# A change to a kernel

A Trainium2 kernel in Tile. Each change is traced through the code before it is run; then its result is given, and at the end why.

## The inputs

From the reference program:

~~~python
D_MODEL = 1024
BATCH = 1
SEQ = 256
DEPTH = 2
EPS = 1e-6
D_FF = -(-8 * D_MODEL // (3 * 256)) * 256
POOL_WINDOWS = (2, 4, 8, 16)
POOL_WIDTH = D_MODEL // 2
POOL_GROUP = POOL_WIDTH // len(POOL_WINDOWS)
HGRN_HEADS = 4
HGRN_DK = 128
HGRN_DV = (D_MODEL // 2) // HGRN_HEADS
HGRN_CHUNK = 64
HGRN_KW = HGRN_HEADS * HGRN_DK
HGRN_VW = HGRN_HEADS * HGRN_DV
HYB_IN = POOL_WIDTH + 2 * HGRN_KW + 2 * HGRN_VW
HYB_OUT = POOL_WIDTH + HGRN_VW
DIL_GROUPS = ((128, 1), (512, 4), (2048, 16))
ATT_HEADS_PER_GROUP = 8
ATT_HEAD_DIM = 64
ATT_GROUP_WIDTH = ATT_HEADS_PER_GROUP * ATT_HEAD_DIM
N_ATT_HEADS = len(DIL_GROUPS) * ATT_HEADS_PER_GROUP
ATT_QKV = 3 * len(DIL_GROUPS) * ATT_GROUP_WIDTH
ATT_OUT = ATT_GROUP_WIDTH
REL_BUCKETS = 32
REL_MAX_DIST = 2048
N_HYB = (DEPTH + 1) // 2
N_ATT = DEPTH // 2
D_MIX = D_MODEL
FOX_HEADS = 8
FOX_HEAD_DIM = 64
FOX_WIDTH = FOX_HEADS * FOX_HEAD_DIM
Q_BLOCK = 128
S5_WIDTH = D_MIX - FOX_WIDTH
S5_GROUP = 16
S5_STATE = 64
def setup_inputs(seed=0):
    out = dict(first_inputs(seed))
    for name, value in second_inputs(seed + 1).items():
        if name != "x":
            out[name + "_2"] = value
    return out
def setup_inputs(seed=0):
    import zlib
    import numpy as np
    out = dict(_drawn_inputs(seed))
    spreads = {}
    factors = {'s5_a_re_2': 64.0,
     's5_a_im_2': 33.464,
     's5_log_dt_2': 41.136,
     's5_b_re_2': 40.496,
     's5_b_im_2': 38.424,
     's5_c_re_2': 51.176,
     's5_c_im_2': 43.112,
     's5_b_glu_2': 52.529,
     'mlstm_conv_b_2': 27.375,
     'mlstm_i_bias_2': 36.987,
     'moe_b_group_2': 22.079,
     'moe_b_expert_2': 26.955}
    for name, (base, spread) in spreads.items():
        noise = np.random.default_rng([zlib.crc32(name.encode()), seed]).standard_normal(out[name].shape)
        drawn = base * np.exp(spread * noise) if base else spread * noise
        out[name] = jnp.asarray(drawn.astype(out[name].dtype))
    for name, factor in factors.items():
        out[name] = (out[name] * factor).astype(out[name].dtype)
    return out
~~~

## The kernel

This version passes the check below. Parts that the changes do not touch are left out, as marked.

~~~python
import math
from contextlib import ExitStack
import numpy as np
import concourse.bass as bass
import concourse.tile as tile
from concourse import mybir
F32 = mybir.dt.float32
F32R = mybir.dt.float32r
BF = mybir.dt.bfloat16
U32 = mybir.dt.uint32
I32 = mybir.dt.int32
AF = mybir.ActivationFunctionType
# ... lines 13 to 23 left out
UNIT = 1024
# ... lines 25 to 73 left out
    P = np.zeros((128, 4, 3, 128), np.float32)
    for g, w in enumerate((2, 4, 8, 16)):
        for s0 in range(2):
# ... lines 77 to 95 left out
def pack(inputs):
    I = {k: _f32(v) for k, v in inputs.items()}
# ... lines 98 to 110 left out
        u.append(form_a(np.concatenate([a, b], axis=2).reshape(1024, 2 * D_FF)))
# ... lines 112 to 168 left out
    cw = I["mlstm_conv_w_2"][0].reshape(4, 2, 8, 128).transpose(3, 2, 1, 0)
# ... lines 170 to 190 left out
class K:
    def __init__(self, tc, a, out, ctx):
        self.tc, self.nc, self.a, self.out = tc, tc.nc, a, out
        nc = self.nc
        E = ctx.enter_context
        self.con = E(tc.tile_pool(name="con", bufs=1))
        self.rawp = E(tc.tile_pool(name="raw", bufs=6))
        self.spl = E(tc.tile_pool(name="spl", bufs=4))
        self.res = E(tc.tile_pool(name="res", bufs=1))
        self.sm = E(tc.tile_pool(name="sm", bufs=2))
        self.tmp = E(tc.tile_pool(name="tmp", bufs=2))
# ... lines 202 to 206 left out
        self.plan = []
        self.ready = []
# ... lines 209 to 212 left out
        self.ident = cm[:, 0:128]
# ... lines 214 to 220 left out
    def later(self):
        st = ExitStack()
# ... lines 223 to 225 left out
    def nm(self, s):
        self.n += 1
        return f"{s}_{self.n}"
    def raw(self, name, i):
        t = self.rawp.tile([128, UNIT], F32, tag="raw", name=self.nm("raw"))
# ... lines 231 to 247 left out
    AHEAD = 2
    def prepare(self):
        nc = self.nc
        name, i = self.plan.pop(0)
        r = self.raw(name, i)
        hi = self.spl.tile([128, UNIT], F32R, tag="whi", name=self.nm("whi"))
        lo = self.spl.tile([128, UNIT], F32R, tag="wlo", name=self.nm("wlo"))
        nc.scalar.copy(hi, r)
        e = nc.gpsimd if (name, i) in self.early else nc.vector
        e.tensor_tensor(lo, r, hi.bitcast(F32), op=ALU.subtract)
        self.ready.append(((name, i), hi, lo))
    def split(self, name, i):
        while self.plan and len(self.ready) <= self.AHEAD:
            self.prepare()
        key, hi, lo = self.ready.pop(0)
# ... lines 263 to 266 left out
    def plan_of(st):
        R = range
        if st == 0:
            return ([("hyb_fq", i) for i in R(8)] + [("hyb_uv", i) for i in R(8)] + [("hyb_g", i) for i in R(4)]
                    + [("hyb_out", i) for i in R(8)])
        if st in (1, 3):
            l = st // 2
            o = [[("ffn_in", l * 44 + 2 * j), ("ffn_in", l * 44 + 2 * j + 1), ("ffn_out", l * 22 + j - 1)] for j in R(22)]
            return o[0][:2] + sum(o[1:], []) + [("ffn_out", l * 22 + 21)]
        if st == 2:
            return [("att_v", i) for i in R(12)] + [("att_qk", i) for i in R(24)] + [("att_out", i) for i in R(4)]
        if st == 4:
            return ([("ev_u", i) for i in R(4)] + [("ev_v", i) for i in R(4)] + [("ev_qk", i) for i in R(8)]
                    + [("ev_out", i) for i in R(4)] + [("s5_glu", i) for i in R(2)]
                    + [("ev_out", i) for i in R(4, 8)])
        if st == 6:
            return ([("od_qk", i) for i in R(16)] + [("od_v", i) for i in R(8)] + [("od_o", i) for i in R(8)]
                    + [("od_out", i) for i in R(8)])
        return []
    def split_act(self, hi, lo, src, eng=None):
        nc = self.nc
        nc.scalar.copy(hi, src)
        (eng or nc.vector).tensor_tensor(lo, src, hi.bitcast(F32), op=ALU.subtract)
    def psw(self, name="pw"):
        return self.pw.tile([128, 512], F32, tag="w", name=self.nm(name))
    def pso(self, name="po"):
        return self.po.tile([128, 512], F32, tag="o", name=self.nm(name))
    def proj_b(self, act, name, u0, nk, ps):
        nc = self.nc
        hi, lo = act
        for kk in range(nk):
            wh, wl = self.split(name, u0 + kk)
            for k2 in range(2):
                k = kk * 2 + k2
                first = (k == 0)
# ... lines 302 to 308 left out
    def proj_a(self, act, name, u, o):
        nc = self.nc
        hi, lo = act
# ... lines 312 to 317 left out
    def proj_a2(self, act, name, u, ps=None):
# ... lines 319 to 332 left out
    def small_a(self, act, w, nm_):
        nc = self.nc
        hi, lo = act
        wh, wl = w
        ps = self.psw(nm_)
# ... lines 338 to 344 left out
    def act_tiles(self):
        hi = self.res.tile([128, 8, 256], F32R, tag="hTh", name=self.nm("hTh"))
        lo = self.res.tile([128, 8, 256], F32R, tag="hTl", name=self.nm("hTl"))
        return hi, lo
    def feat(self, act, t, src, r, s8):
        nc = self.nc
        hi, lo = act
# ... lines 352 to 355 left out
        for q in range(2):
# ... lines 357 to 368 left out
            ks = slice(q * 4, q * 4 + 4)
# ... lines 370 to 373 left out
    def rsqrt(self, vh):
        V = self.nc.vector
# ... lines 376 to 378 left out
        V.tensor_scalar(t.bitcast(I32), vh.bitcast(I32), 1, None, op0=ALU.logical_shift_right)
# ... lines 380 to 406 left out
    def first_norm(self, i):
        act = self.act_tiles()
        s8, ab, _ = self.mods[i]
        for t in range(2):
            r = self.rms_of(self.halves(self.x[t]))
            u = self.tmp.tile([128, D], F32, tag="big", name=self.nm("xa"), bufs=2)
# ... lines 413 to 415 left out
    def join(self, ps, i, nxt):
        nc = self.nc
        act = self.act_tiles()
        gp = self.mods[i][2]
        us, rs = [], []
        for t in range(2):
            u = self.tmp.tile([128, D], F32, tag="big", name=self.nm("pay"), bufs=2)
# ... lines 423 to 429 left out
        for t in range(2):
# ... lines 431 to 434 left out
            if nxt:
                s8, ab, _ = self.mods[i + 1]
# ... lines 437 to 458 left out
    def modulation(self, i, nbs=range(6)):
# ... lines 460 to 462 left out
        for nb in nbs:
# ... lines 464 to 483 left out
            if nb < 2:
                pt = self.psw("modt")
# ... lines 486 to 506 left out
    def ffn(self, act, l, hook=None):
        nc = self.nc
        ps = [[self.pso("fo") for n in range(2)] for t in range(2)]
        with self.tc.tile_pool(name=f"ff{l}", bufs=2) as P:
# ... lines 511 to 543 left out
    def out_proj(self, ps, yact, name, ks, nk):
        yh, yl = yact
        for k in ks:
            self.down(ps, (yh[:, k, :], yl[:, k, :]), name, k, k == 0, k == nk - 1)
    def y_tiles(self):
        yh = self.res.tile([128, 8, 256], F32R, tag="yh", name=self.nm("yh"))
        yl = self.res.tile([128, 8, 256], F32R, tag="yl", name=self.nm("yl"))
        return yh, yl
    def hybrid(self, act):
        nc, tc, a = self.nc, self.tc, self.a
        with tc.tile_pool(name="hy", bufs=1) as P:
            yact = self.y_tiles()
            yh, yl = yact
            M = P.tile([128, 9, 128], F32R, name="hM")
            for i0, i1 in ((0, 8), (8, 9)):
                Mr = self.rawp.tile([128, i1 - i0, 128], F32, tag="raw", name=self.nm("raw"))
# ... lines 560 to 590 left out
            for u in range(2):
# ... lines 592 to 602 left out
                for h in range(2):
                    c = slice(h * 256, h * 256 + 256)
                    hd = u * 2 + h
# ... lines 606 to 614 left out
                for t in range(2):
                    pt = self.psw("hlt")
# ... lines 617 to 627 left out
            def levels(t, g, hp):
# ... lines 629 to 631 left out
                for hh in range(2):
                    h = 2 * hp + hh
                    hs = slice(h * 128, (h + 1) * 128)
# ... lines 635 to 695 left out
            for g in range(4):
                gs = slice(g * 128, (g + 1) * 128)
# ... lines 698 to 715 left out
            for t in range(2):
                po = self.psw("ho")
                for h in range(4):
                    hs = slice(h * 128, (h + 1) * 128)
# ... lines 720 to 726 left out
                for h in range(4):
                    hs = slice(h * 128, (h + 1) * 128)
                    nc.scalar.activation(sq[:, hs], po[:, hs], AF.Square, accum_out=ssq[:, t, h:h + 1])
                r = self.rstd_of(ssq[:, t, :], 1.0 / 128, EPS)
                pt = self.psw("hot")
                for h in range(4):
                    hs = slice(h * 128, (h + 1) * 128)
# ... lines 734 to 752 left out
        ps = self.psw("arb")
# ... lines 754 to 758 left out
    def dilated(self, act):
        nc, tc, a = self.nc, self.tc, self.a
        with tc.tile_pool(name="at", bufs=1) as P:
            yact = self.y_tiles()
            yh, yl = yact
# ... lines 764 to 782 left out
            for pr in range(4):
# ... lines 784 to 794 left out
                for hh in range(2):
                    slot = pr * 2 + hh
                    PT = P.tile([128, 2, 3, 256], F32, tag="apt", name=self.nm("apt"), bufs=2)
                    for t in range(2):
# ... lines 799 to 829 left out
                        for s in range(t + 1):
                            pt = self.psw("apt")
# ... lines 832 to 844 left out
    def ln_setup(self, i):
        nc = self.nc
        gr = self.res.tile([128, D], F32, tag="gp", name=self.nm("lngr"), bufs=2)
        br = self.res.tile([128, D], F32, tag="gp", name=self.nm("lnbr"), bufs=2)
        nc.sync.dma_start(out=gr, in_=self.a["ln_g"][i:i + 1, :].to_broadcast([128, D]))
        nc.sync.dma_start(out=br, in_=self.a["ln_b"][i:i + 1, :].to_broadcast([128, D]))
        b8 = self.sm.tile([8, 128], F32, tag="s8", name=self.nm("lnb8"))
        nc.sync.dma_start(out=b8, in_=self.a["ln_b"][i].rearrange("(k n) -> k n", k=8))
        return gr, br, b8
    def ln(self, ps, cols_, last=False):
        nc = self.nc
        gr, br, b8 = cols_
        V = nc.vector
# ... lines 858 to 860 left out
            z = self.tmp.tile([128, D], F32, tag="big", name=self.nm("lnz"), bufs=2)
# ... lines 862 to 886 left out
    def s5_tables(self, P):
# ... lines 888 to 891 left out
        are, aim = pr[:, 0], pr[:, 1]
# ... lines 893 to 926 left out
        v.tensor_tensor(den, are, are, op=ALU.mult)
# ... lines 928 to 940 left out
        for q in range(4):
            js = slice(q * 4, q * 4 + 4)
            E = P.tile([128, 4, 2, 256], F32, tag="s5E", name=self.nm("s5E"), bufs=2)
# ... lines 944 to 967 left out
    def s5_maps(self, P):
# ... lines 969 to 971 left out
        c0 = self.rawp.tile([128, 2, 16, 32], F32, tag="raw", name=self.nm("raw"))
# ... lines 973 to 985 left out
    def even(self, act):
        nc, tc, a = self.nc, self.tc, self.a
        with tc.tile_pool(name="ev", bufs=1) as P:
            yact = self.y_tiles()
            yh, yl = yact
# ... lines 991 to 1012 left out
            def state_space(jj):
                bt = self.rawp.tile([128, 4, 2, 128], F32, tag="raw", name=self.nm("raw"))
# ... lines 1015 to 1017 left out
                    tb = self.rawp.tile([128, 2, 2, 256], F32, tag="raw", name=self.nm("raw"))
# ... lines 1019 to 1021 left out
                for q in range(4):
                    j = jj * 4 + q
                    cb = tabs[q // 2][:, q % 2, 0:1, :].to_broadcast([128, 2, 256])
                    sb = tabs[q // 2][:, q % 2, 1:2, :].to_broadcast([128, 2, 256])
# ... lines 1026 to 1036 left out
                    mg = self.s5m[:, j:j + 1].to_broadcast([128, 256])
                    for i in range(2):
                        nc.vector.tensor_tensor_scan(h[:, i, :], mg, m1[:, i, :], 0.0, ALU.mult, ALU.add)
                    oc = P.tile([128, 2, 256], F32, tag="eoc", name=self.nm("eoc"), bufs=4)
                    os_ = P.tile([128, 2, 256], F32, tag="eos", name=self.nm("eos"), bufs=4)
                    nc.gpsimd.tensor_tensor(oc, h, cb, op=ALU.mult)
                    nc.gpsimd.tensor_tensor(os_, h, sb, op=ALU.mult)
                    outs.append((j, oc, os_))
                py = self.psw("ey")
                terms = ((0, 0, 0), (0, 1, 2), (1, 0, 2), (1, 1, 1))
                for ti, (w, i, ci) in enumerate(terms):
                    for q, (j, oc, os_) in enumerate(outs):
                        nc.tensor.matmul(py[32 * q:32 * q + 32, 0:256], s5c[:, ci, j, :], (oc, os_)[w][:, i, :],
# ... lines 1050 to 1056 left out
            def fox(pr):
# ... lines 1058 to 1064 left out
                for hh in range(2):
                    hd = pr * 2 + hh
                    PT = P.tile([128, 2, 256], F32, tag="ept", name=self.nm("ept"), bufs=2)
                    PTs.append(PT)
                    sel = self.ident[0:8, hd:hd + 1].to_broadcast([8, 128])
                    ps = self.pso("es")
                    pt = self.pso("ept")
                    for t in range(2):
# ... lines 1073 to 1088 left out
                        for s in range(t + 1):
                            nc.tensor.transpose(pt[:, (t + s) * 128:(t + s + 1) * 128], sc[:, s * 128:(s + 1) * 128], self.ident)
                        nc.scalar.copy(PT[:, 0:t + 1, ts], pt[:, t * 128:t * 128 + W].rearrange("p (s t) -> p s t", t=128))
                po = self.pso("eo")
                for hh in range(2):
                    hd = pr * 2 + hh
                    o = po[hh * 64:hh * 64 + 64, 0:256]
                    vs = slice(hd * 64, hd * 64 + 64)
                    nc.tensor.matmul(o, v[:, 0, vs], PTs[hh][:, 0, :], start=True, stop=False)
                    nc.tensor.matmul(o[:, 128:256], v[:, 1, vs], PTs[hh][:, 1, 128:256], start=False, stop=True)
                nc.scalar.copy(yh[:, pr, :], po[:, 0:256])
                nc.vector.tensor_tensor(yl[:, pr, :], po[:, 0:256], yh[:, pr, :].bitcast(F32), op=ALU.subtract)
# ... lines 1101 to 1103 left out
            for t in range(2):
                nc.scalar.copy(v[:, t, :], pv[t])
# ... lines 1106 to 1112 left out
            self.split_act(yh[:, 4:8, :], yl[:, 4:8, :], yg)
            wl = [self.split("s5_glu", kk) for kk in range(2)]
            pgs = [self.psw("eg") for _ in range(2)]
            for n in range(4):
                o = pgs[n // 2][:, (n % 2) * 256:(n % 2) * 256 + 256]
                for k in range(4):
                    wh, wlo = wl[k // 2]
                    c2 = slice(k % 2 * 512 + n * 128, k % 2 * 512 + n * 128 + 128)
                    nc.tensor.matmul(o, wh[:, c2], yh[:, 4 + k, :], start=(k == 0), stop=False)
                    nc.tensor.matmul(o, wh[:, c2], yl[:, 4 + k, :], start=False, stop=False)
                    nc.tensor.matmul(o, wlo[:, c2], yh[:, 4 + k, :], start=False, stop=(k == 3))
            for n in range(4):
# ... lines 1125 to 1128 left out
                self.split_act(yh[:, 4 + n, :], yl[:, 4 + n, :], yg[:, n, :])
            self.out_proj(acc, yact, "ev_out", range(4, 8), 8)
            return acc
    def logsig_tok(self, fT, c0, fb, lf, P, pre):
        nc = self.nc
        n = lf.shape[-1]
        pt = self.psw("lst")
        for t in range(2):
            nc.tensor.transpose(pt[:, t * 32:(t + 1) * 32], fT[:, t * 128:(t + 1) * 128], self.ident[0:32, 0:32])
        z = P.tile([128, 2, n], F32, name=pre + "lsz")
        src = pt[:, 0:64].rearrange("p (t h) -> p t h", t=2)
        nc.vector.tensor_tensor(z, src[:, :, c0:c0 + n], fb[:, None, :].to_broadcast([128, 2, n]), op=ALU.add)
# ... lines 1141 to 1145 left out
        return pt
    def mlstm(self, act):
        nc, tc, a = self.nc, self.tc, self.a
        with tc.tile_pool(name="ml", bufs=1) as P:
            yact = self.y_tiles()
            yh, yl = yact
            pf = self.small_a(act, self.small_w("od_if"), "mf")
            fT = P.tile([32, 256], F32, name="mfT")
            nc.scalar.copy(fT, pf)
            bb = P.tile([128, 16], F32, name="mbb")
            nc.sync.dma_start(out=bb, in_=a["od_bias"][0:1, :].to_broadcast([128, 16]))
            lf = P.tile([128, 2, 8], F32, name="mlf")
            pt = self.logsig_tok(fT, 8, bb[:, 8:16], lf, P, "m")
            li = P.tile([128, 2, 8], F32, name="mli")
            nc.vector.tensor_tensor(li, pt[:, 0:64].rearrange("p (t h) -> p t h", t=2)[:, :, 0:8],
                                    bb[:, None, 0:8].to_broadcast([128, 2, 8]), op=ALU.add)
# ... lines 1162 to 1164 left out
            nc.tensor.matmul(pc[:8, 256:384], li[:, 0, :], self.ident, start=True, stop=True)
            nc.tensor.matmul(pc[:8, 384:512], li[:, 1, :], self.ident, start=True, stop=True)
# ... lines 1167 to 1174 left out
            for i in range(2):
                for t in range(2):
                    nc.tensor.transpose(pm[:, (i * 2 + t) * 8:(i * 2 + t) * 8 + 8], cm[:, i, t * 128:(t + 1) * 128],
                                        self.ident[0:8, 0:8])
# ... lines 1179 to 1185 left out
            for hd in range(8):
                p = self.proj_a2(act, "od_qk", hd * 2, self.pso("mqk"))
                qk = P.tile([128, 2, 256], F32, tag="mqk", name=self.nm("mqk"), bufs=2)
                for i in range(2):
                    z = p[:, i * 256:(i + 1) * 256]
                    nc.scalar.activation(qk[:, i, :], z, AF.Identity, bias=cv[:, hd, i, 4:5], scale=cv[:, hd, i, 3:4])
                    for tap in (2, 1, 0):
                        d = 3 - tap
                        nc.vector.scalar_tensor_tensor(qk[:, i, d:256], z[:, 0:256 - d], cv[:, hd, i, tap:tap + 1],
                                                       qk[:, i, d:256], op0=ALU.mult, op1=ALU.add)
                nc.scalar.activation(qs[:, hd], qk, AF.Silu)
            PT = P.tile([128, 8, 2, 256], F32, name="mPT")
            def scores(hd):
                sel = self.ident[0:8, hd:hd + 1].to_broadcast([8, 128])
                pg = self.psw("mg")
                ps = self.psw("ms")
                pt = self.psw("mpt")
                for t in range(2):
# ... lines 1204 to 1209 left out
                    nc.scalar.activation(dm, dm, AF.Exp, bias=ncm[:, t, hd:hd + 1])
                    nc.tensor.matmul(ps[:, cs], qs[:, hd, 0, ts], qs[:, hd, 1, 0:W], start=True, stop=True)
# ... lines 1212 to 1216 left out
                    nc.vector.tensor_tensor(dn, dn, emt[:, t, hd:hd + 1], op=ALU.max)
# ... lines 1218 to 1220 left out
                    for s in range(t + 1):
                        nc.tensor.transpose(pt[:, (t + s) * 128:(t + s + 1) * 128], dm[:, s * 128:(s + 1) * 128], self.ident)
                    nc.scalar.copy(PT[:, hd, 0:t + 1, ts], pt[:, cs].rearrange("p (s t) -> p s t", t=128))
            v = P.tile([128, 2, 1024], F32, name="mv")
            for n in range(2):
# ... lines 1226 to 1229 left out
                for t in range(2):
                    nc.scalar.copy(v[:, t, n * 512:(n + 1) * 512], pv[t])
            for u in range(4):
# ... lines 1233 to 1236 left out
                for hh in range(2):
                    hd = 2 * u + hh
                    vs = slice(hd * 128, hd * 128 + 128)
                    o = po[:, hh * 256:hh * 256 + 256]
                    nc.tensor.matmul(o, v[:, 0, vs], PT[:, hd, 0, :], start=True, stop=False)
                    nc.tensor.matmul(o[:, 128:256], v[:, 1, vs], PT[:, hd, 1, 128:256], start=False, stop=True)
                y = P.tile([128, 2, 256], F32, tag="myo", name=self.nm("myo"), bufs=2)
                nc.vector.tensor_tensor(y, po.rearrange("p (c t) -> p c t", c=2), so, op=ALU.mult)
                self.split_act(yh[:, 2 * u:2 * u + 2, :], yl[:, 2 * u:2 * u + 2, :], y)
# ... lines 1246 to 1248 left out
    def gating(self, act, gw, gb, P):
# ... lines 1250 to 1253 left out
        nc.scalar.copy(gT, pg)
        pt = self.psw("gt")
        for t in range(2):
            nc.tensor.transpose(pt[:, t * 32:(t + 1) * 32], gT[:, t * 128:(t + 1) * 128], self.ident[0:32, 0:32])
        lg = P.tile([128, 2, 20], F32, name="glg")
        v.tensor_tensor(lg, pt[:, 0:64].rearrange("p (t h) -> p t h", t=2)[:, :, 0:20],
                        gb[:, None, :].to_broadcast([128, 2, 20]), op=ALU.add)
        k = [0]
        def T(shape):
            k[0] += 1
            return P.tile(shape, F32, name=f"gs{k[0]}")
        def first_of(eq):
            c = T([128, 2, 4])
# ... lines 1267 to 1269 left out
            o = T([128, 2, 4])
            v.scalar_tensor_tensor(o, c, 1.0, eq, op0=ALU.is_equal, op1=ALU.mult)
# ... lines 1272 to 1274 left out
        m = T([128, 2, 1])
        v.tensor_reduce(m, g, axis=AX.X, op=ALU.max)
        d = T(B4)
        v.tensor_tensor(d, g, m.to_broadcast(B4), op=ALU.subtract)
        eq = T(B4)
        v.tensor_scalar(eq, d, 0.0, None, op0=ALU.is_equal)
        ohg = first_of(eq)
        e = T(B4)
        nc.scalar.activation(e, d, AF.Exp)
        s = T([128, 2, 1])
        v.tensor_reduce(s, e, axis=AX.X, op=ALU.add)
        gval = T([128, 2, 1])
        v.reciprocal(gval, s)
        pr = T([128, 2, 4, 4])
        ea = lg[:, :, 4:20].rearrange("p t (g j) -> p t g j", g=4)
        for t in range(2):
            v.tensor_tensor(pr[:, t], ea[:, t], ohg[:, t, :, None].to_broadcast([128, 4, 4]), op=ALU.mult)
        sel = T(B4)
        for t in range(2):
            v.tensor_reduce(sel[:, t, :], pr[:, t].rearrange("p g j -> p j g"), axis=AX.X, op=ALU.add)
        m2 = T([128, 2, 1])
        v.tensor_reduce(m2, sel, axis=AX.X, op=ALU.max)
        v.tensor_tensor(sel, sel, m2.to_broadcast(B4), op=ALU.subtract)
        ex = T(B4)
        nc.scalar.activation(ex, sel, AF.Exp)
        sx = T([128, 2, 1])
        v.tensor_reduce(sx, ex, axis=AX.X, op=ALU.add)
        v.reciprocal(sx, sx)
        v.tensor_tensor(ex, ex, sx.to_broadcast(B4), op=ALU.mult)
        v1 = T([128, 2, 1])
        v.tensor_reduce(v1, ex, axis=AX.X, op=ALU.max)
        eq1 = T(B4)
        v.tensor_tensor(eq1, ex, v1.to_broadcast(B4), op=ALU.is_equal)
        oh1 = first_of(eq1)
        ex2 = T(B4)
        v.scalar_tensor_tensor(ex2, oh1, -2.0, ex, op0=ALU.mult, op1=ALU.add)
        v2 = T([128, 2, 1])
        v.tensor_reduce(v2, ex2, axis=AX.X, op=ALU.max)
        eq2 = T(B4)
        v.tensor_tensor(eq2, ex2, v2.to_broadcast(B4), op=ALU.is_equal)
        oh2 = first_of(eq2)
        sv = T([128, 2, 1])
        v.tensor_tensor(sv, v1, v2, op=ALU.add)
        v.reciprocal(sv, sv)
        v.tensor_tensor(sv, sv, gval, op=ALU.mult)
        oh12 = T(B4)
        v.tensor_tensor(oh12, oh1, oh2, op=ALU.add)
        mask = P.tile([128, 2, 4, 4], BF, name="gmask")
        for t in range(2):
            v.tensor_tensor(mask[:, t], ohg[:, t, :, None].to_broadcast([128, 4, 4]),
                            oh12[:, t, None, :].to_broadcast([128, 4, 4]), op=ALU.mult)
        v.tensor_tensor(oh1, oh1, v1.to_broadcast(B4), op=ALU.mult)
        v.tensor_tensor(oh2, oh2, v2.to_broadcast(B4), op=ALU.mult)
        v.tensor_tensor(oh1, oh1, oh2, op=ALU.add)
        v.tensor_tensor(oh1, oh1, sv.to_broadcast(B4), op=ALU.mult)
        comb = T([128, 2, 4, 4])
        for t in range(2):
            v.tensor_tensor(comb[:, t], ohg[:, t, :, None].to_broadcast([128, 4, 4]),
# ... lines 1333 to 1339 stand in the diff
        acc = self.acc_tiles()
        with tc.tile_pool(name=f"moe{l}", bufs=1) as P:
            order = []
# ... lines 1343 to 1363 stand in the diff
                k, t = fifo.pop(0)
                assert k == (e, i), (k, e, i)
                return t
            y0, y1 = self.y_tiles()
            xh = y0.rearrange("p k t -> p (k t)").rearrange("p (t d) -> p t d", t=2)
            xl = y1.rearrange("p k t -> p (k t)").rearrange("p (t d) -> p t d", t=2)
            for t in range(2):
                nc.scalar.copy(xh[:, t, :], self.x[t])
                V.tensor_tensor(xl[:, t, :], self.x[t], xh[:, t, :].bitcast(F32), op=ALU.subtract)
            io = P.tile([128, 64], F32, name="io")
            nc.sync.dma_start(out=io, in_=a["c_iota"])
            gw = self.small_w("moe_gw", l)
            gb = P.tile([128, 20], F32, name="ggb")
            nc.sync.dma_start(out=gb, in_=a["moe_gb"][l:l + 1, :].to_broadcast([128, 20]))
            fetch(len(ring))
            tri = P.tile([128, 256], BF, name="tri")
            nc.gpsimd.tensor_copy(tri, self.triu)
            one = P.tile([128, 128], BF, name="oneb")
            nc.gpsimd.memset(one, 1.0)
            comb, mask = self.gating(act, gw, gb, P)
            pr = self.psw("rk")
            nc.tensor.matmul(pr[:, 0:16], tri[:, 0:128], mask[:, 0, :], start=True, stop=True)
            nc.tensor.matmul(pr[:, 16:32], tri[:, 128:256], mask[:, 0, :], start=True, stop=False)
            nc.tensor.matmul(pr[:, 16:32], tri[:, 0:128], mask[:, 1, :], start=False, stop=True)
            for t in range(2):
# ... lines 1389 to 1404 stand in the diff
                V.scalar_tensor_tensor(rem, pr[:, 32:48], c, rem, op0=ALU.is_gt, op1=ALU.add)
            totf = P.tile([128, 1], F32, name="totf")
            V.tensor_reduce(totf, rem, axis=AX.X, op=ALU.add)
# ... lines 1408 to 1455 stand in the diff
                    V.scalar_tensor_tensor(yl[:, c], y[n], cw, yh[:, c].bitcast(F32), op0=ALU.mult, op1=ALU.subtract)
                return yh, yl
            def scatter(oT, ys, first, last):
                yh, yl = ys
                for t in range(2):
                    for n in range(2):
                        c = slice(n * 512, n * 512 + 512)
# ... lines 1463 to 1502 stand in the diff
                    return P.tile(shape, dt, tag=f"v{k[0]}", name=self.nm("v"))
                has = T([128, 16])
                V.tensor_scalar(has, rem, 0.0, None, op0=ALU.is_gt)
                cs = T([128, 16])
                V.tensor_tensor_scan(cs, self.ones[:, 0:16], has, 0.0, ALU.mult, ALU.add)
                sel = T([128, 16])
                V.scalar_tensor_tensor(sel, cs, 1.0, has, op0=ALU.is_equal, op1=ALU.mult)
# ... lines 1510 to 1522 stand in the diff
                V.scalar_tensor_tensor(sc, sel, 1.0, rem, op0=ALU.mult, op1=ALU.mult, accum_out=r1)
                pb = T([128, 2])
                cb = T([128, 2])
                for t in range(2):
                    V.scalar_tensor_tensor(sc, sel, 1.0, pos[:, t, :], op0=ALU.mult, op1=ALU.mult,
                                           accum_out=pb[:, t:t + 1])
                    V.scalar_tensor_tensor(sc, sel, 1.0, comb[:, t, :], op0=ALU.mult, op1=ALU.mult,
                                           accum_out=cb[:, t:t + 1])
                V.scalar_tensor_tensor(pb, r1.to_broadcast([128, 2]), -64.0, pb, op0=ALU.mult, op1=ALU.add)
                V.tensor_tensor(rem, rem, sel, op=ALU.subtract)
                oh = T([128, 2, 2, 64], F32R)
                oc = T([128, 2, 2, 64])
                for t in range(2):
                    V.tensor_tensor(oh[:, t], io[:, None, :].to_broadcast([128, 2, 64]),
                                    pb[:, t:t + 1, None].to_broadcast([128, 2, 64]), op=ALU.is_equal)
                    V.tensor_scalar(oc[:, t], oh[:, t].bitcast(F32), cb[:, t:t + 1], None, op0=ALU.mult)
                xg = T([128, 1024])
                for n in range(2):
                    ps = self.psw("xg")
                    c = slice(n * 512, n * 512 + 512)
                    for t in range(2):
                        o = oh[:, t].rearrange("p h s -> p (h s)")
# ... lines 1545 to 1558 stand in the diff
                        k_ = i * 2 + k2
                        for h in range(2):
# ... lines 1561 to 1577 stand in the diff
        return acc
    def run(self, lo=0, hi=8):
        nc, tc = self.nc, self.tc
        act = None
        self.plan = [u for st in range(lo, min(hi, 5)) for u in self.plan_of(st)]
        self.early = {u for st in range(lo + 1, 7) for u in self.plan_of(st)[:3]}
        if lo == 6:
            self.plan = self.plan_of(6)
        self.hi = hi
        def hook(P):
            self.s5_tables(P)
            self.att_bias(P)
        if lo < 4:
            self.mod_setup()
            for _ in self.modulation(lo, (0, 1, 2, 3)):
                pass
            self.bg.append(self.modulation(lo, (4, 5)))
        if 1 < lo < 5:
            with tc.tile_pool(name="s5t", bufs=2) as P:
                hook(P)
        for st in range(lo, hi):
            if st < 4:
                if st == lo and st < 3 and st + 1 < hi:
                    self.bg.append(self.modulation(st + 1))
                self.every = self.EVERY[st]
                if act is None:
                    act = self.first_norm(st)
                if st == 0:
                    ps = self.hybrid(act)
                elif st == 2:
                    ps = self.dilated(act)
                else:
                    ps = self.ffn(act, st // 2, hook if st == 1 else None)
                self.drain()
                if st < 2 and st + 2 < hi:
                    self.bg.append(self.modulation(st + 2))
                act = self.join(ps, st, st < 3 and st + 1 < hi)
# ... lines 1615 to 1627 stand in the diff
                nc.sync.dma_start(out=self.out[t * 128:(t + 1) * 128, :], in_=self.x[t])
    def raw_feat(self):
        nc = self.nc
        act = self.act_tiles()
        for t in range(2):
            self.feat(act, t, self.x[t], None, None)
        return act
def build(tc, aps, out, lo=0, hi=8):
    with ExitStack() as ctx:
        k = K(tc, aps, out, ctx)
        k.dram = ctx.enter_context(tc.tile_pool(name="dr", bufs=1, space=DRAM))
        k.run(lo, hi)
def kernel(**inputs):
    import concourse.bacc as bacc
# ... lines 1642 to 1644 left out
    aps = {n: nc.dram_tensor(f"in_{n}", v.shape, mybir.dt.from_np(v.dtype), kind="ExternalInput").ap()
           for n, v in arrays.items()}
    out = nc.dram_tensor("out_0", (S, D), F32, kind="ExternalOutput").ap()
# ... lines 1648 to 1651 left out
~~~

## The check

Each version is built for the chip and then run in the instruction-level simulator with its race detector on. The run must end, and the outputs must be finite and agree with the reference within bounds. A version can fail by a data race, a semaphore race, a deadlock, NaN or inf, wrong values, a read of memory that it has not written, or a refusal by the build. The simulator fills memory that was never written with NaN and refuses most reads of bytes that still belong to an earlier tile. Tile gives a tile its slot at its first write; tiles of one tag take their slots in the order in which the code first writes them, while other ready work may be reordered; a deadlock over slots is found when the kernel is built.

## Change 1, to the kernel above

~~~diff
--- before.py
+++ after.py
@@ -1333,7 +1333,13 @@
                             oh1[:, t, None, :].to_broadcast([128, 4, 4]), op=ALU.mult)
         return comb.rearrange("p t g j -> p t (g j)"), mask.rearrange("p t g j -> p t (g j)")
     CAP = 64
-    MW = 4
+    MW = 8
+    def gate_up(self, G, xT, s0, w, i, c0, c1):
+        for k2 in range(2):
+            k = i * 2 + k2
+            for h in range(2):
+                self.nc.tensor.matmul(G[64 * h:64 * h + 64, :], xT[:, k, s0 + 64 * h:s0 + 64 * h + 64],
+                                      w[h][:, k2 * 512 + c0:k2 * 512 + c1], start=(k == 0), stop=(k == 7))
     def moe(self, act, l):
         nc, tc, a = self.nc, self.tc, self.a
         V = nc.vector
@@ -1343,21 +1349,26 @@
             for p in range(8):
                 for i in (0, 1, 2, 3, 4, 5):
                     order += [(2 * p, i), (2 * p + 1, i)]
-            ring = ["whi", "raw", "wlo", "raw", "mw"] * 4 + ["raw"] * 6
-            ring = ["whi", "wlo", "raw"] * 4 + ["raw"] * 2 + ["mw"] * self.MW
-            pools = {"whi": self.spl, "wlo": self.spl, "raw": self.rawp, "mw": P}
+            ring = ["ab"] + ["mw"] * self.MW + ["whi", "wlo", "raw"] * 4 + ["raw", "big", "gp"] * 2
+            pools = {"whi": self.spl, "wlo": self.spl, "raw": self.rawp, "mw": P, "ab": self.res, "gp": self.res,
+                     "big": self.tmp}
+            bufs = {"mw": self.MW, "gp": 2}
             fifo = []
             nf = [0]
             def tile_of(kind):
-                kw = {"bufs": self.MW} if kind == "mw" else {}
+                kw = {"bufs": bufs[kind]} if kind in bufs else {}
                 return pools[kind].tile([128, UNIT], F32, tag=kind, name=self.nm("mw"), **kw)
+            def place(left):
+                while left < len(ring) and nf[0] >= len(ring) and ring[nf[0] % len(ring)] == "mw":
+                    nf[0] += 1
+                nf[0] += 1
+                return tile_of(ring[(nf[0] - 1) % len(ring)])
             def fetch(n=1):
                 for _ in range(n):
                     if not order:
                         return
                     e, i = order.pop(0)
-                    t = tile_of(ring[nf[0] % len(ring)])
-                    nf[0] += 1
+                    t = place(len(order))
                     nc.sync.dma_start(out=t, in_=a["moe_w"][l * 16 + e, i])
                     fifo.append(((e, i), t))
             def get(e, i):
@@ -1389,16 +1400,6 @@
                 nc.tensor.matmul(pr[:, 32:48], one, mask[:, t, :], start=(t == 0), stop=(t == 1))
             pos = P.tile([128, 2, 16], F32, name="pos")
             V.tensor_tensor(pos, pr[:, 0:32].rearrange("p (t e) -> p t e", t=2), mask, op=ALU.mult)
-            OH = P.tile([128, 2, 1024], F32R, name="OH")
-            OC = P.tile([128, 2, 1024], F32, name="OC")
-            for g in range(4):
-                gs = slice(g * 256, g * 256 + 256)
-                for t in range(2):
-                    o = OH[:, t, gs].rearrange("p (e s) -> p e s", e=4)
-                    V.tensor_tensor(o, io[:, None, :].to_broadcast([128, 4, 64]),
-                                    pos[:, t, g * 4:g * 4 + 4, None].to_broadcast([128, 4, 64]), op=ALU.is_equal)
-                    nc.gpsimd.tensor_tensor(OC[:, t, gs].rearrange("p (e s) -> p e s", e=4), o.bitcast(F32),
-                                            comb[:, t, g * 4:g * 4 + 4, None].to_broadcast([128, 4, 64]), op=ALU.mult)
             rem = P.tile([128, 16], F32, name="rem")
             V.tensor_scalar(rem, pr[:, 32:48], 64.0, None, op0=ALU.is_gt)
             for c in (128.0, 192.0):
@@ -1408,48 +1409,53 @@
             tot = P.tile([128, 1], I32, name="tot")
             V.tensor_copy(tot, totf)
             def gather(g):
+                OH = P.tile([128, 2, 256], F32R, tag="OH", name=self.nm("OH"), bufs=2)
+                OC = P.tile([128, 2, 256], F32, tag="OC", name=self.nm("OC"), bufs=2)
+                for t in range(2):
+                    o = OH[:, t, :].rearrange("p (e s) -> p e s", e=4)
+                    V.tensor_tensor(o, io[:, None, :].to_broadcast([128, 4, 64]),
+                                    pos[:, t, g * 4:g * 4 + 4, None].to_broadcast([128, 4, 64]), op=ALU.is_equal)
+                    nc.gpsimd.tensor_tensor(OC[:, t, :].rearrange("p (e s) -> p e s", e=4), o.bitcast(F32),
+                                            comb[:, t, g * 4:g * 4 + 4, None].to_broadcast([128, 4, 64]), op=ALU.mult)
                 tag = ("hTh", "hTl")[g % 2]
                 xT = self.res.tile([128, 8, 256], F32, tag=tag, name=self.nm("xT"))
-                gs = slice(g * 256, g * 256 + 256)
                 for q in range(4):
                     ps = self.psw("xg")
                     for kk in range(2):
                         ks = slice((q * 2 + kk) * 128, (q * 2 + kk) * 128 + 128)
                         o = ps[:, kk * 256:kk * 256 + 256]
                         for t in range(2):
-                            nc.tensor.matmul(o, xh[:, t, ks], OH[:, t, gs], start=(t == 0), stop=False)
-                            nc.tensor.matmul(o, xl[:, t, ks], OH[:, t, gs], start=False, stop=(t == 1))
+                            nc.tensor.matmul(o, xh[:, t, ks], OH[:, t, :], start=(t == 0), stop=False)
+                            nc.tensor.matmul(o, xl[:, t, ks], OH[:, t, :], start=False, stop=(t == 1))
                     evac(xT[:, q * 2:q * 2 + 2, :], ps.rearrange("p (k t) -> p k t", k=2), q)
-                return xT
+                return xT, OC
             def evac(dst, v, q):
                 if q % 2:
                     V.tensor_copy(dst, v)
                 else:
                     nc.scalar.copy(dst, v)
-            def back(oc, S_):
+            def back(oc, own=""):
                 pt = self.psw("oT")
                 for t in range(2):
                     nc.tensor.transpose(pt[:, t * 128:(t + 1) * 128], oc[t], self.ident)
-                cw = P.tile([128, 1], F32, tag="cw", name=self.nm("cw"), bufs=3)
-                oT = P.tile([128, 256], F32R, tag="oT", name=self.nm("oT"), bufs=2)
+                cw = P.tile([128, 1], F32, tag="cw" + own, name=self.nm("cw"), bufs=1 if own else 3)
+                oT = P.tile([128, 256], F32R, tag="oT" + own, name=self.nm("oT"), bufs=1 if own else 2)
                 V.tensor_scalar(oT, pt[:, 0:256], 0.0, None, op0=ALU.not_equal)
                 V.tensor_reduce(cw, pt[:, 0:256], axis=AX.X, op=ALU.add)
                 return oT, cw
             def hidden(G):
-                n = G.shape[1]
-                s = P.tile([128, 2, 128], F32, tag="hs", name=self.nm("hs"), bufs=2)
-                nc.scalar.activation(s[:, 0:n, :], G[:, :, 0, :], AF.Silu)
-                h = P.tile([128, 2, 128], F32, tag="hd", name=self.nm("hd"), bufs=2)
-                V.tensor_tensor(h[:, 0:n, :], s[:, 0:n, :], G[:, :, 1, :], op=ALU.mult)
+                s = P.tile([128, 128], F32, tag="hs", name=self.nm("hs"), bufs=2)
+                nc.scalar.activation(s, G[:, 0, :], AF.Silu)
+                h = P.tile([128, 128], F32, tag="hd", name=self.nm("hd"), bufs=2)
+                V.tensor_tensor(h, s, G[:, 1, :], op=ALU.mult)
                 pt = self.psw("hT")
-                for f in range(n):
-                    nc.tensor.transpose(pt[:, f * 128:(f + 1) * 128], h[:, f, :], self.ident)
-                hT = P.tile([128, 2, 128], F32, tag="hT", name=self.nm("hT"), bufs=2)
-                nc.scalar.copy(hT[:, 0:n, :], pt[:, 0:n * 128].rearrange("p (f s) -> p f s", f=n))
+                nc.tensor.transpose(pt[:, 0:128], h, self.ident)
+                hT = P.tile([128, 128], F32, tag="hT", name=self.nm("hT"), bufs=2)
+                nc.scalar.copy(hT, pt[:, 0:128])
                 return hT
             def scaled(y, cw):
-                yh = P.tile([128, 1024], F32R, tag="yh", name=self.nm("yh"), bufs=2)
-                yl = P.tile([128, 1024], F32R, tag="yl", name=self.nm("yl"), bufs=2)
+                yh = P.tile([128, 1024], F32R, tag="yh", name=self.nm("yh"), bufs=1)
+                yl = P.tile([128, 1024], F32R, tag="yl", name=self.nm("yl"), bufs=1)
                 for n in range(2):
                     c = slice(n * 512, n * 512 + 512)
                     nc.scalar.activation(yh[:, c], y[n], AF.Copy, scale=cw)
@@ -1463,40 +1469,7 @@
                         ts = slice(t * 128, t * 128 + 128)
                         nc.tensor.matmul(acc[t][n], oT[:, ts], yh[:, c], start=first, stop=False, skip_group_check=True)
                         nc.tensor.matmul(acc[t][n], oT[:, ts], yl[:, c], start=False, stop=last, skip_group_check=True)
-            xT = gather(0)
-            late = None
-            for p in range(8):
-                G = self.psw("mg")
-                for i in range(4):
-                    w = [get(2 * p + h, i) for h in range(2)]
-                    for k2 in range(2):
-                        k = i * 2 + k2
-                        for h in range(2):
-                            s0 = (p % 2) * 128 + 64 * h
-                            nc.tensor.matmul(G[64 * h:64 * h + 64, :], xT[:, k, s0:s0 + 64],
-                                             w[h][:, k2 * 512:(k2 + 1) * 512], start=(k == 0), stop=(k == 7))
-                    fetch(2)
-                if late is not None:
-                    scatter(*late)
-                oT, cw = back([OC[:, t, p * 128:(p + 1) * 128] for t in range(2)], 128)
-                hT = hidden(G.rearrange("p (f h c) -> p f h c", f=2, h=2))
-                if p % 2 == 1 and p < 7:
-                    xT = gather(p // 2 + 1)
-                y = [self.psw("my") for n in range(2)]
-                for f in range(2):
-                    w = [get(2 * p + h, 4 + f) for h in range(2)]
-                    for n in range(2):
-                        for h in range(2):
-                            nc.tensor.matmul(y[n][64 * h:64 * h + 64, :], hT[:, f, 64 * h:64 * h + 64],
-                                             w[h][:, n * 512:(n + 1) * 512], start=(f == 0), stop=(f == 1))
-                    fetch(2)
-                late = (oT, scaled(y, cw), p == 0, p == 7)
-            scatter(*late)
-            if l == 0 and self.hi > 6:
-                self.plan = self.plan_of(6)
-                while len(self.ready) <= self.AHEAD:
-                    self.prepare()
-            def block(b):
+            def front(b):
                 k = [0]
                 def T(shape, dt=F32):
                     k[0] += 1
@@ -1510,13 +1483,13 @@
                 sc = T([128, 16])
                 ef = T([128, 1])
                 V.scalar_tensor_tensor(sc, sel, 1.0, io[:, 0:16], op0=ALU.mult, op1=ALU.mult, accum_out=ef)
-                V.tensor_scalar(ef, ef, float(l * 16 - 1), None, op0=ALU.add)
+                V.tensor_scalar(ef, ef, float(l * 16 - 1), float(l * 16), op0=ALU.add, op1=ALU.max)
                 ei = T([128, 1], I32)
                 V.tensor_copy(ei, ef)
                 e = nc.values_load(ei[0:1, 0:1], engines=[mybir.EngineType.SP], min_val=l * 16, max_val=l * 16 + 15)
                 w = []
                 for i in range(6):
-                    t = tile_of("raw")
+                    t = tile_of("mw" if b == 0 else "raw")
                     nc.sync.dma_start(out=t, in_=a["moe_w"][bass.ds(e, 1), i].rearrange("o p n -> (o p) n"))
                     w.append(t)
                 r1 = T([128, 1])
@@ -1545,14 +1518,16 @@
                         nc.tensor.matmul(ps, o, xh[:, t, c], start=(t == 0), stop=False)
                         nc.tensor.matmul(ps, o, xl[:, t, c], start=False, stop=(t == 1))
                     nc.scalar.copy(xg[:, c], ps)
-                xb = T([128, 8, 128])
-                for q in range(4):
+                own = "" if b else "0"
+                xb = P.tile([128, 8, 128], F32, tag="xb" + own, name=self.nm("xb"))
+                for q in range(2):
                     ps = self.psw("xt")
-                    for kk in range(2):
-                        k_ = q * 2 + kk
+                    for kk in range(4):
+                        k_ = q * 4 + kk
                         nc.tensor.transpose(ps[:, kk * 128:kk * 128 + 128], xg[:, k_ * 128:(k_ + 1) * 128], self.ident)
-                    evac(xb[:, q * 2:q * 2 + 2, :], ps[:, 0:256].rearrange("p (k t) -> p k t", k=2), q)
-                oT, cw = back([oc[:, t].rearrange("p h s -> p (h s)") for t in range(2)], 128)
+                    evac(xb[:, q * 4:q * 4 + 4, :], ps.rearrange("p (k t) -> p k t", k=4), q)
+                return w, xb, back([oc[:, t].rearrange("p h s -> p (h s)") for t in range(2)], own)
+            def rest(w, xb, oT, cw):
                 G = self.psw("mg")
                 for i in range(4):
                     for k2 in range(2):
@@ -1561,17 +1536,64 @@
                             c0 = k2 * 512 + h * 256
                             nc.tensor.matmul(G[64 * h:64 * h + 64, 0:256], xb[:, k_, 64 * h:64 * h + 64],
                                              w[i][:, c0:c0 + 256], start=(k_ == 0), stop=(k_ == 7))
-                hT = hidden(G[:, 0:256].rearrange("p (f h c) -> p f h c", f=1, h=2))
+                hT = hidden(G[:, 0:256].rearrange("p (h c) -> p h c", h=2))
                 y = [self.psw("my") for n in range(2)]
                 for n in range(2):
                     for h in range(2):
-                        nc.tensor.matmul(y[n][64 * h:64 * h + 64, :], hT[:, 0, 64 * h:64 * h + 64],
+                        nc.tensor.matmul(y[n][64 * h:64 * h + 64, :], hT[:, 64 * h:64 * h + 64],
                                          w[4 + h][:, n * 512:(n + 1) * 512], start=True, stop=True)
                 scatter(oT, scaled(y, cw), False, True)
+            xT, OC = gather(0)
+            late = None
+            for p in range(8):
+                s0 = (p % 2) * 128
+                parts = ((0, 512),) if p < 7 else ((0, 256), (256, 512))
+                ws = None
+                Gs = []
+                for c0, c1 in parts:
+                    G = self.psw("mg")[:, 0:c1 - c0]
+                    if ws is None:
+                        ws = []
+                        for i in range(4):
+                            ws.append([get(2 * p + h, i) for h in range(2)])
+                            if p == 7:
+                                continue
+                            self.gate_up(G, xT, s0, ws[i], i, c0, c1)
+                            fetch(2)
+                    if p == 7:
+                        for i in range(4):
+                            self.gate_up(G, xT, s0, ws[i], i, c0, c1)
+                    Gs.append(G)
+                if late is not None:
+                    scatter(*late)
+                oT, cw = back([OC[:, t, s0:s0 + 128] for t in range(2)])
+                hT = []
+                for G in Gs:
+                    v = G.rearrange("p (f h c) -> p f h c", h=2, c=128)
+                    hT += [hidden(v[:, f]) for f in range(v.shape[1])]
+                if p % 2 == 1 and p < 7:
+                    xT, OC = gather(p // 2 + 1)
+                y = [self.psw("my") for n in range(2)]
+                for f in range(2):
+                    w = [get(2 * p + h, 4 + f) for h in range(2)]
+                    for n in range(2):
+                        for h in range(2):
+                            nc.tensor.matmul(y[n][64 * h:64 * h + 64, :], hT[f][:, 64 * h:64 * h + 64],
+                                             w[h][:, n * 512:(n + 1) * 512], start=(f == 0), stop=(f == 1))
+                    fetch(2)
+                late = (oT, scaled(y, cw), p == 0, p == 7)
+                if p == 6:
+                    first = front(0)
+            scatter(*late)
+            if l == 0 and self.hi > 6:
+                self.plan = self.plan_of(6)
+                while len(self.ready) <= self.AHEAD:
+                    self.prepare()
             n = nc.values_load(tot[0:1, 0:1], min_val=0, max_val=7)
             def more(b):
                 with tc.If(n > b):
-                    block(b)
+                    w, xb, (oT, cw) = first if b == 0 else front(b)
+                    rest(w, xb, oT, cw)
                     if b < 6:
                         more(b + 1)
             more(0)
@@ -1615,13 +1637,12 @@
             else:
                 if act is None:
                     act = self.raw_feat()
-                c = self.ln_setup(st - 4)
-                if st == 4:
-                    ps = self.even(act)
-                elif st == 6:
-                    ps = self.mlstm(act)
+                if st % 2:
+                    ps = self.moe(act, (st - 5) // 2)
+                    c = self.ln_setup(st - 4)
                 else:
-                    ps = self.moe(act, (st - 5) // 2)
+                    c = self.ln_setup(st - 4)
+                    ps = self.even(act) if st == 4 else self.mlstm(act)
                 act = self.ln(ps, c, last=(st == 7))
         if hi < 8:
             for t in range(2):
~~~

### Trace

Step 1. The hunks in order.
- `MW` goes from 4 to 8. `gate_up` is new and issues the gate/up matmuls of a pair over columns c0 to c1.
- The ring is redrawn over tags `ab`, `mw`, `whi`, `wlo`, `raw`, `big` and `gp`. `place` skips `mw` late in the stream.
- `OH` and `OC` shrink from one [128,2,1024] each to rotating [128,2,256] built in `gather`, which now returns `OC`.
- `back` gets private tags `cw0` and `oT0`. `hidden` handles one f at a time. `scaled` drops to one buffer.
- `block` splits into `front` and `rest`. `front(0)` runs outside the If after p == 6, with weights on `mw`, an index clamp and a private `xb0`.
- The main loop moves below these functions, and pair 7 is computed in two column halves.
- In `run`, `ln_setup` moves after `moe` for odd stages.

Step 2. Ring counts. The length is 1 + 8 + 12 + 6 = 27: one `ab`, 8 `mw`, 4 `whi`, 4 `wlo`, 6 `raw`, 2 `big`, 2 `gp`. The printed buffer counts are spl 4, raw 6, tmp 2, gp 2 and mw 8, so each of these tags is filled exactly once per lap. `order` holds 8 × 12 = 96, and `fetch(len(ring))` takes indices 0 to 26.

Step 3. Steady state. At p = 0, i = 0, indices 0 and 1 are consumed, then `fetch(2)` places 27 (`ab`) and 28 (first `mw`). Their slots held 0 and 1, whose readers are already traced. At p = 3, i = 0, indices 36 and 37 are consumed and 63 and 64 (`whi`, `wlo`) reuse them. The distance of 27 holds while nothing is skipped.

Step 4. The skip. It needs `left < 27`, so index ≥ 69. Lap 3 is nf 54 to 80, and its `mw` entries are indices 55 to 62, with left 40 to 33, so they are kept. Index 81 is `ab` again (nf 81). Index 82 has left 13: nf runs over 82 to 89 and lands on 90, position 9, `whi`. Indices 82 to 95 take positions 9 to 22.

Step 5. Can index 82 deadlock? Its `whi` slot was last given to index 63, yet it is fetched right after about index 55 is consumed, at p = 4. The DMA must wait for the readers of 63, which are at p = 5. Those readers need tiles up to 63 and no later DMA: all earlier fetches stand ahead of 82 on SP. The readers of 82 are at p = 6. The dependence points forward only, and likewise for 83 to 95 against 64 to 76. No cycle forms.

Step 6. `front(0)` takes six `mw` tiles at the end of p = 6. The last `mw` users are indices 55 to 62; 60 to 62 are read at p = 5. At least six of the eight slots free without any later work. All 96 fetches are issued by p = 5, since 69 ≤ 72. The SP register load of `ei` needs `rem`, which comes from the rank matmuls, and `io`, loaded ahead of the fetches, so an early or late place in the queue closes no loop.

Step 7. Borrowed tags. Does anything hold `gp` or `big` inside `moe`? `ln_setup` of the same stage would hold both `gp` slots across the whole function; its new place after `self.moe` removes that. The earlier `ln` tiles have all their readers before the fetches. Afterwards `gr` and `br` wait for the readers of pairs up to 7. `b8` sits on tag `s8`, not on `gp` or `big`. The allocation of tag `ab` elsewhere is left out, so its size and count cannot be compared.

Step 8. Per-group masks. `gather(0)` serves p = 0 and 1, and `gather(1)` comes at p = 1 after `back` has been traced with the old `OC`. At p = 2, s0 = 0 reads group 1, columns 0 to 127, i.e. experts 4 and 5. At p = 7, s0 = 128 of group 3 gives experts 14 and 15. The old index p*128 equals (p//2)*256 + s0. The GpSimd multiply has only SBUF operands, which is legal.

Step 9. `hidden`. For p < 7, `v` is [128,2,2,128], and `v[:, f]` gives gate at 0 and up at 1, as the old code had. The two `hT` tiles fit two buffers; the next pair's wait for this pair's down matmuls, traced earlier. For p = 7 each G is [128,256], f is inferred as 1, and two calls give `hT[0]` and `hT[1]`. The weight columns 0:256 and 256:512 of each k2 half are f = 0 and f = 1.

Step 10. PSUM at p = 7. Two `mg` banks are held while `back` takes a bank and gives it back, and each `hidden` takes its bank only after its own G has been read. `acc` takes four banks if `acc_tiles`, left out, uses `pso` as `ffn` does. Two held banks plus one are needed before the first G frees, and `y` needs two once both are free. The count of `pw` is not printed, but p < 7 already needs `mg` and transpose banks, and `scores` holds three (`mg`, `ms`, `mpt`). Three is enough here.

Step 11. Accumulation bits. In `gate_up`, h = 0 writes partitions 0 to 63 and h = 1 writes 64 to 127. The Trainium skill's PSUM page states that a starting matmul clears the bits of the bank only on the quadrants it writes, so the halves are independent. Each half runs k = 0 to 7 with one start. At p = 7 each column half has its own bank, so no second start clears a live sum.

Step 12. `front(0)` with no overflow. `sel` is all zero and `ef` sums to 0. Then 0 + l*16 - 1 would lie below `min_val`; `op1=ALU.max` with l*16 closes it. `r1` and `pb` are 0. Does the iota contain 0? The old `OH` compared it against masked `pos`, whose unassigned tokens are 0, and expert e is found as value minus 1 through `float(l * 16 - 1)`, so it starts at 1. `oh` is zero, `xg` is finite zero, and nothing of it is scattered.

Step 13. With overflow, `rem` is reduced once per front, before block 1, as before; `tot` is made earlier from the full `rem`. `first if b == 0 else front(b)` yields a three-part tuple. `w`, `xb0`, `oT0` and `cw0` have single users, so pair 7's `back` and `front(1)` cannot displace them. Do the `v` scratch tags outlive the If? Their readers for b = 0 are all in `front(0)`.

Step 14. `xb`: q = 0 and 1, four transposes each fill all 512 columns, and the evacuation covers k 0 to 3 and 4 to 7. Complete.

Step 15. `yh` and `yl` with one buffer: `scatter(*late)` is traced before the next `scaled`, and the last one before `rest`. No held tile is needed by its own successor. The `start` of acc stays with p = 0, and `front(0)` does not touch acc.

Step 16. Space inside the moe pool, per partition. `mw` +16 KiB; `OH`/`OC` from 16 to 8, -8; `yh`/`yl` -8; `hs`, `hd`, `hT` -3; `xb0` +4; `oT0` +1; `cw0` small. Net about +2 KiB, more if `ab` were new or smaller. The full total cannot be formed from the printed lines.

Step 17. Weighing. No wrong index, unwritten read or slot cycle was found. The riskiest new access is the register-indexed weight load outside the If, closed by the max clamp, and its `mw` slots, closed by the skip in `place`. The remaining doubts are space and the hidden `ab` allocation. The forecast is a pass.

Verdict before the run: it passes the check (chance of passing: 77 in 100).

### Result

The version passed the check.

## Why change 1 passed

A near version deadlocked:

~~~text
DeadlockException: Deadlock detected!
Tile v_2170_11057 (needed by I-10993, BassTileConditionalBlock from kernel.py::1591) is waiting for a slot of tag 'v13' of pool 'moe0' (bufs=1); all of that tag's slots are held by v_2109_10806.
If the tiles on a line above must be live at the same time, raise bufs= for their tag or give some of them another tag.
  line 1666, in kernel: with tile.TileContext(nc) as tc:
~~~

From that version to this one (the hunks that bear on the fault; 2 others are left out):

~~~diff
--- before.py
+++ after.py
@@ -1433,10 +1435,10 @@
                 else:
                     nc.scalar.copy(dst, v)
-            def back(oc):
+            def back(oc, own=""):
                 pt = self.psw("oT")
                 for t in range(2):
                     nc.tensor.transpose(pt[:, t * 128:(t + 1) * 128], oc[t], self.ident)
-                cw = P.tile([128, 1], F32, tag="cw", name=self.nm("cw"), bufs=3)
-                oT = P.tile([128, 256], F32R, tag="oT", name=self.nm("oT"), bufs=2)
+                cw = P.tile([128, 1], F32, tag="cw" + own, name=self.nm("cw"), bufs=1 if own else 3)
+                oT = P.tile([128, 256], F32R, tag="oT" + own, name=self.nm("oT"), bufs=1 if own else 2)
                 V.tensor_scalar(oT, pt[:, 0:256], 0.0, None, op0=ALU.not_equal)
                 V.tensor_reduce(cw, pt[:, 0:256], axis=AX.X, op=ALU.add)
@@ -1488,5 +1490,5 @@
                 w = []
                 for i in range(6):
-                    t = place() if b == 0 else tile_of("mw")
+                    t = tile_of("mw" if b == 0 else "raw")
                     nc.sync.dma_start(out=t, in_=a["moe_w"][bass.ds(e, 1), i].rearrange("o p n -> (o p) n"))
                     w.append(t)
@@ -1517,5 +1519,6 @@
                         nc.tensor.matmul(ps, o, xl[:, t, c], start=False, stop=(t == 1))
                     nc.scalar.copy(xg[:, c], ps)
-                xb = T([128, 8, 128])
+                own = "" if b else "0"
+                xb = P.tile([128, 8, 128], F32, tag="xb" + own, name=self.nm("xb"))
                 for q in range(2):
                     ps = self.psw("xt")
@@ -1524,5 +1527,5 @@
                         nc.tensor.transpose(ps[:, kk * 128:kk * 128 + 128], xg[:, k_ * 128:(k_ + 1) * 128], self.ident)
                     evac(xb[:, q * 4:q * 4 + 4, :], ps.rearrange("p (k t) -> p k t", k=4), q)
-                return w, xb, back([oc[:, t].rearrange("p h s -> p (h s)") for t in range(2)])
+                return w, xb, back([oc[:, t].rearrange("p h s -> p (h s)") for t in range(2)], own)
             def rest(w, xb, oT, cw):
                 G = self.psw("mg")
~~~

The easiest break is a tile written in `front(0)`, before the If, and read in `rest` inside `with tc.If(n > b):`. Such a block is scheduled as one unit, and `more(b + 1)` nests `front(1)` in it. The slot can be released only after the whole outer block, so a same-tag tile that the block needs can never get it when no slot is spare.

The near version had `xb = T([128, 8, 128])`. Counting the T calls in `front` gives has 1, cs 2, sel 3, sc 4, ef 5, ei 6, r1 7, pb 8, cb 9, oh 10, oc 11, xg 12, xb 13. That is the message's tag 'v13', bufs=1, needed by the BassTileConditionalBlock. The holder v_2109_10806 is likely block 0's xb and v_2170_11057 block 1's.

Now `own = "" if b else "0"` gives block 0 the tag `xb0`, and `back` gives it `oT0` and `cw0`. The message does not name these two tags. With two `oT` and three `cw` slots, block 0's hold would leave at least one free; whether sharing them could also have built is not shown. `tile_of("mw" if b == 0 else "raw")` keeps the six held weights off the tag of later blocks. The other T tiles of block 0 are last read in `front(0)`, outside the If.

The unit rule comes from how Tile schedules an If; the message confirms the slot cycle.

On a chip. No chip run of this version is shown, and a pass in the simulator leaves that open.

The trace in hindsight. The forecast was right. Step 13 decided it: private tags for block 0, and scratch whose readers all lie in `front(0)`. It treated the risk as displacement and missed that the If is one unit, so the danger was a slot wait inside it. It also says "`w`, `xb0`, `oT0` and `cw0` have single users". For `w` that is false: tag `mw` also serves stream indices 1 to 8, 28 to 35 and 55 to 62, all read by p = 5, as step 6 uses. Step 7 also says that `gr` and `br` wait for pairs up to 7. The last `gp` entries are indices 77 and 80, both of pair 6, because the final lap stops at position 22, before the `gp` places 23 and 26. Step 17 ranked the clamp and the skip as riskiest, not these tags. The recounts of 27 ring places, index 82 at nf 90 and +2 KiB hold. Steps 7, 10, 12 and 16 leaned on left-out lines; the pass settles space, PSUM slots and `ab` for this build.

To carry over. When work is hoisted out of a Tile If while its results are read inside, list every tile that crosses the boundary. Check that nothing in that If, nested blocks included, needs a slot of the same tag beyond those left free.
